# A change to a kernel

A Trainium2 kernel in Tile. Each change is traced through the code before it is run; then its result is given, and at the end why.

## The inputs

From the reference program:

~~~python
D_MODEL = 1024
BATCH = 1
SEQ = 1024
DEPTH = 1
HG_EXPAND = 128
HG_HEADS = D_MODEL // HG_EXPAND
HG_DK = HG_EXPAND
HG_DV = D_MODEL // HG_HEADS
HG_QK = HG_HEADS * HG_DK
HG_WIDTH = HG_HEADS * HG_DV
HG_CHUNK = 64
RET_HEADS = D_MODEL // 256
RET_DK = D_MODEL // RET_HEADS
RET_DV = 2 * RET_DK
RET_QK = RET_HEADS * RET_DK
RET_WIDTH = RET_HEADS * RET_DV
RET_CHUNK = 128
ROPE_BASE = 10000.0
D_FF = 4 * D_MODEL
DEEPNORM_ALPHA = (2 * DEPTH) ** 0.25
DEEPNORM_BETA = (8 * DEPTH) ** -0.25
LN_EPS = 1e-5
HEAD_NORM_EPS = 1e-6
ADA_SCALE = 0.1
IN_SIZES = (HG_QK, HG_QK, HG_WIDTH, HG_WIDTH,
            RET_QK, RET_QK, RET_WIDTH, RET_WIDTH,
            D_MODEL, D_MODEL)
IN_WIDTH = sum(IN_SIZES)
kernel_name = "hgrn2_retention_gated_hybrid_deepnorm_adaln"
_drawn_inputs = setup_inputs
def setup_inputs(seed: int = 0) -> dict:
    key = jax.random.key(seed)
    ks = jax.random.split(key, 20)
    f32 = jnp.float32
    def nrm(k, shape, scale):
        return jax.random.normal(k, shape, f32) * scale
    x = nrm(ks[0], (BATCH, SEQ, D_MODEL), 1.0)
    c = nrm(ks[1], (BATCH, D_MODEL), 1.0)
    positions = jnp.broadcast_to(jnp.arange(SEQ, dtype=jnp.int32), (BATCH, SEQ))
    lb_logits = nrm(ks[2], (DEPTH, HG_QK), 0.5)
    w_ada = nrm(ks[3], (DEPTH, D_MODEL, 6 * D_MODEL), ADA_SCALE * D_MODEL ** -0.5)
    b_ada = nrm(ks[4], (DEPTH, 6 * D_MODEL), 0.01)
    w_in = nrm(ks[5], (DEPTH, D_MODEL, IN_WIDTH), D_MODEL ** -0.5)
    w_pa = nrm(ks[6], (DEPTH, HG_WIDTH, D_MODEL), HG_WIDTH ** -0.5)
    w_pb = nrm(ks[7], (DEPTH, RET_WIDTH, D_MODEL), RET_WIDTH ** -0.5)
    w_o = nrm(ks[8], (DEPTH, D_MODEL, D_MODEL), DEEPNORM_BETA * D_MODEL ** -0.5)
    ln1_g = 1.0 + nrm(ks[9], (DEPTH, D_MODEL), 0.02)
    ln1_b = nrm(ks[10], (DEPTH, D_MODEL), 0.02)
    w_up = nrm(ks[11], (DEPTH, D_MODEL, D_FF), D_MODEL ** -0.5)
    b_up = nrm(ks[12], (DEPTH, D_FF), 0.02)
    w_down = nrm(ks[13], (DEPTH, D_FF, D_MODEL), DEEPNORM_BETA * D_FF ** -0.5)
    b_down = nrm(ks[14], (DEPTH, D_MODEL), 0.02)
    ln2_g = 1.0 + nrm(ks[15], (DEPTH, D_MODEL), 0.02)
    ln2_b = nrm(ks[16], (DEPTH, D_MODEL), 0.02)
    return {"x": x, "c": c, "positions": positions, "lb_logits": lb_logits,
            "w_ada": w_ada, "b_ada": b_ada, "w_in": w_in, "w_pa": w_pa, "w_pb": w_pb,
            "w_o": w_o, "ln1_g": ln1_g, "ln1_b": ln1_b, "w_up": w_up, "b_up": b_up,
            "w_down": w_down, "b_down": b_down, "ln2_g": ln2_g, "ln2_b": ln2_b}
def setup_inputs(seed=0):
    import zlib
    import numpy as np
    out = dict(_drawn_inputs(seed))
    spreads = {}
    factors = {'b_ada': 4.632,
     'ln1_g': 2.721,
     'ln1_b': 2.771,
     'b_up': 4.681,
     'b_down': 18.06,
     'ln2_g': 8.215,
     'ln2_b': 8.181}
    for name, (base, spread) in spreads.items():
        noise = np.random.default_rng([zlib.crc32(name.encode()), seed]).standard_normal(out[name].shape)
        drawn = base * np.exp(spread * noise) if base else spread * noise
        out[name] = __import__('jax').numpy.asarray(drawn.astype(out[name].dtype))
    for name, factor in factors.items():
        out[name] = (out[name] * factor).astype(out[name].dtype)
    return out
~~~

## The kernel

This version passes the check below. Parts that the changes do not touch are left out, as marked.

~~~python
# ... lines 1 to 5 stand in the diff
from concourse import mybir
F32 = mybir.dt.float32
F32R = mybir.dt.float32r
I32 = mybir.dt.int32
U8 = mybir.dt.uint8
AF = mybir.ActivationFunctionType
ALU = mybir.AluOpType
PSUM = bass.MemoryType.PSUM
DRAM = bass.MemoryType.DRAM
P = 128
T = 1024
D = 1024
KT = D // P
HH = 8
RH = 4
# ... lines 21 to 25 left out
C_HQ, C_HF, C_HI, C_HG = 0, 1024, 2048, 3072
C_RQ, C_RK, C_RV, C_RG = 4096, 5120, 6144, 8192
C_GA, C_GB = 10240, 11264
# ... lines 29 to 31 left out
K_ID, K_CAUSAL, K_THETA, K_VSC, K_OSC = 0, 128, 256, 257, 289
N_CONST = 321
DOWN_TAIL = 6
N_LARGE = 14
H_SIZES = (2, 8, 32)
N_MASK = P + 64 + 3 * 192
# ... lines 38 to 44 stand in the diff
    j = np.arange(P)[:, None]
    i = np.arange(P)[None, :]
# ... lines 47 to 67 left out
def weave(a, b, na, nb):
    da = db = False
    ia = ib = 0
    while not (da and db):
        if not da and (db or ia * nb <= ib * na):
            ia += 1
            da = next(a, a) is a
        elif not db:
            ib += 1
            db = next(b, b) is b
def drain(g):
    for _ in g:
        pass
# ... lines 81 to 84 left out
    def tile(self, shape, dtype=F32, **kw):
        n, size = math.prod(shape[1:]), 1 if dtype == U8 else 4
        full = -(-n * size // LINE) * LINE // size
        if full == n:
            return self.pool.tile(list(shape), dtype, **kw)
        t = self.pool.tile([shape[0], full], dtype, **kw)[:, :n]
        return t if len(shape) == 2 else t.rearrange("p (a b) -> p a b", a=shape[1])
class Trunk:
# ... lines 93 to 96 left out
        self.cb = {}
    def later(self, steps, fn):
        self.pend.append([steps, fn])
    def tick(self, flush=False):
        for p in self.pend:
            p[0] -= 1
        while self.pend and (flush or self.pend[0][0] <= 0):
            self.pend.pop(0)[1]()
    def uid(self, s):
        self.n += 1
        return f"{s}_{self.n}"
# ... lines 108 to 110 left out
    def ps(self, tag, shape=(P, 512)):
        bufs = {"d": 3, "a": 2, "b": 1, "c": 2}[tag]
        t = self.psum.tile([P, 512], F32, tag="ps_" + tag, bufs=bufs, name=self.uid("ps" + tag))
        return t[:shape[0], :shape[1]]
    def ut(self, dt=F32R, k=4):
        t = self.up.tile([P, 2048], dt, tag="U", bufs=N_LARGE, name=self.uid("U"))
        return t.rearrange("p (k t) -> p k t", k=k)
    def ublk(self, k, half):
        hi, lo = self.cb[("B11", "B12", "B21", "B22")[2 * (k // 4) + half]]
        return hi[:, k % 4], lo[:, k % 4]
    def split(self, hi, lo, src):
        self.nc.scalar.activation(hi, src, AF.Copy)
        self.nc.vector.tensor_tensor(lo, src, hi.bitcast(F32), op=ALU.subtract)
    def mm3(self, out, wh, wl, uh, ul, start, stop, more=False):
        mm = self.nc.tensor.matmul
        r = mm(out, wh, uh, start=start, stop=False, skip_group_check=more)
        mm(out, wh, ul, start=False, stop=False, skip_group_check=more)
        return r, mm(out, wl, uh, start=False, stop=stop, skip_group_check=more)
    def pieces(self, w, r0, c0):
        return [w[r0 + 512 * i:r0 + 512 * i + 512, c0:c0 + 256].rearrange("(k p) c -> p k c", p=P) for i in (0, 1)]
    def spec_T(self, w, r0, c0, key, place=("w", "w")):
        tiles = []
        for t in (0, 1):
            ops = []
            for i in (0, 1):
                src = (lambda a, t=t: a[:, :, t * P:(t + 1) * P])
                ops.append(((lambda d, i=i: d.rearrange("p (k c) -> p k c", k=8)[:, 4 * i:4 * i + 4, :]), i, src))
            tiles.append((key + (t,), place[t], ops))
        return self.pieces(w, r0, c0), tiles
    def spec_N(self, w, r0, c0, key):
        tiles = [(key + (i,), "w", [((lambda d: d.rearrange("p (k c) -> p k c", k=4)), i, (lambda a: a))]) for i in (0, 1)]
        return self.pieces(w, r0, c0), tiles
    def spec_1(self, ap, key, place="w"):
        return [ap], [(key, place, [((lambda d, a=ap: d if len(a.shape) == 2 else d.rearrange("p (k c) -> p k c", k=a.shape[1])), 0, (lambda a: a))])]
    def in_turn(self, a, b):
        (pa, ta), (pb, tb) = a, b
        tb = [(key, place, [(d, i + len(pa), s) for d, i, s in ops]) for key, place, ops in tb]
        return pa + pb, [ta[0], tb[0], ta[1], tb[1]]
    def specs_S(self, groups):
        V = self.nc.vector
        out, blocks = [], []
        for w, c0, key, inter in groups:
# ... lines 153 to 159 stand in the diff
            blocks.append({
                "A11": lambda r, blk=blk: blk(r[0], 0),
                "A12": lambda r, blk=blk: blk(r[1], 0),
                "A22": lambda r, blk=blk: blk(r[1], 1),
                "S1": lambda r, blk=blk, both=both: both("S1", blk(r[0], 1), blk(r[1], 1), ALU.add),
                "S2": lambda r, blk=blk, both=both, st=st: both("S2", st["S1"], blk(r[0], 0), ALU.subtract),
                "S3": lambda r, blk=blk, both=both: both("S3", blk(r[0], 0), blk(r[0], 1), ALU.subtract),
                "S4": lambda r, blk=blk, both=both, st=st: both("S4", blk(r[1], 0), st["S2"], ALU.subtract)})
        for g, (w, c0, key, inter) in enumerate(groups):
            tiles = [(key + ("A12",), "s", blocks[0]["A12"])] if g == 0 else []
            for b in ("A11", "S1", "S2", "S4", "S3"):
                tiles.append((key + (b,), "s", blocks[g][b]))
            out.append((self.pieces(w, 0, c0), tiles))
            tail = [(key + ("A22",), "s", blocks[g]["A22"])]
            if g + 1 < len(groups):
                nk = groups[g + 1][2]
# ... lines 176 to 184 stand in the diff
                if pcs in ("next", "here"):
                    b = base + (2 if pcs == "next" else 0)
# ... lines 187 to 195 stand in the diff
        self.w_phase = 0
        self.w_next = self.w_split = self.w_load = 0
# ... lines 198 to 203 left out
        t = self.wr.tile([P, 1024], F32, tag="raw", bufs=4, name=self.uid("raw"))
# ... lines 205 to 207 left out
    def _split_to(self, n):
        while self.w_split < min(n, len(self.w_tiles)):
            phase, key, place, ops, ids = self.w_tiles[self.w_split]
            if phase > self.w_phase:
                return
            self._load_to(max(ids) + 3)
            raws = [self.w_raw[i] for i in ids]
            if place == "raw":
                self.w_done[self.w_split] = raws
# ... lines 217 to 225 stand in the diff
            if place == "U":
                t = self.ut(k=2)
                hi, lo = t[:, 0], t[:, 1]
            else:
                hi = self.wp.tile([P, 1024], F32R, tag="wh", bufs=3, name=self.uid("wh"))
                lo = self.wp.tile([P, 1024], F32R, tag="wl", bufs=3, name=self.uid("wl"))
# ... lines 232 to 235 left out
    def W(self, key, k=8, ahead=2):
        assert self.w_tiles[self.w_next][1] == key, (self.w_tiles[self.w_next][1], key)
        place = self.w_tiles[self.w_next][2]
        self._split_to(self.w_next + 1 + ahead)
        r = self.w_done.pop(self.w_next)
        self.w_next += 1
        if place in ("raw", "s"):
            return r
        hi, lo = r
        v = (lambda x: x.rearrange("p (k c) -> p k c", k=k))
        return v(hi), v(lo)
    def dense_T(self, wh, wl, half, rhs=None, tag="d"):
        rhs = rhs or self.ublk
        pd = self.ps(tag)
# ... lines 250 to 254 left out
        hi, lo = self.ut(), self.ut()
        self.cb[name] = (hi, lo)
# ... lines 257 to 260 left out
        V = self.nc.vector
# ... lines 262 to 273 left out
        t4 = tp.tile([P, 4, 512], F32, tag="tf", bufs=1, name=self.uid("tf"))
# ... lines 275 to 280 left out
        wh, wl = self.W(key + (name,), ahead=4)
        uh, ul = self.cb[cb]
# ... lines 283 to 286 left out
    def keep(self, src):
        t = self.et()
        self.nc.scalar.activation(t, src, AF.Copy)
        return t
    def seven(self, groups):
        V = self.nc.vector
        Z = self.ps("c")
        self.product(Z, groups[0][0], "A12", "B21", True)
        for g, (key, use) in enumerate(groups):
            def put(m, half, bank, kept):
                t = self.et()
                V.tensor_tensor(t, bank, kept, op=ALU.add)
                use(m, half, t, False)
# ... lines 300 to 303 left out
            Y = self.ps("a")
# ... lines 305 to 308 left out
            x2 = self.keep(X)
            self.product(Y, key, "S4", "B22", False)
            put(0, 1, Y, x2)
            yield
            self.product(X, key, "S3", "T3", False)
            put(1, 1, X, x3)
            if g + 1 < len(groups):
                Z = self.ps("c")
                self.product(Z, groups[g + 1][0], "A12", "B21", True)
# ... lines 318 to 323 stand in the diff
        self.cst = cp.tile([P, N_CONST], F32, name="cst")
        crow = self.st.tile([8, P], F32, name="crow")
        nc.scalar.dma_start(crow, i["c"].rearrange("o (k p) -> (o k) p", p=P))
        nc.sync.dma_start(self.cst, i["k_const"])
        rows = self.st.tile([P, P], F32, name="rows")
# ... lines 329 to 333 left out
        self.ident = self.cst[:, K_ID:K_ID + P]
# ... lines 335 to 340 left out
        pc = self.ps("c", (P, 8))
        nc.tensor.transpose(pc, crow, self.ident[:8, :8])
        nc.vector.tensor_copy(c, pc)
        sg = self.small[:, 24:32]
        nc.scalar.activation(sg, c, AF.Sigmoid)
        self.cond = self.small[:, 32:40]
        nc.vector.tensor_tensor(self.cond, c, sg, op=ALU.mult)
# ... lines 348 to 351 left out
        nc, cp = self.nc, self.cp
        pc = self.ps("c", (P, P))
# ... lines 354 to 356 left out
        nc, cp = self.nc, self.cp
# ... lines 358 to 369 left out
        sc = self.cond[:, k:k + 1]
# ... lines 371 to 378 left out
        c0 = sec * 8 + k0
# ... lines 380 to 383 left out
        st = self.st
# ... lines 385 to 417 left out
            accs = [st.tile([P, nk * P], F32, tag="acc", bufs=4, name=self.uid("acc")) for _ in ws]
# ... lines 419 to 426 left out
        where = {k0 + j: (gi, j) for gi, (k0, nk) in enumerate(groups) for j in range(nk)}
# ... lines 428 to 444 left out
        banks = [[self.ps("d"), self.ps("d")], [self.ps("d"), self.ps("a")], [self.ps("a"), self.ps("b")]]
# ... lines 446 to 462 left out
        for j, ((wh, wl), bk) in enumerate(zip(wt, banks)):
# ... lines 464 to 469 left out
    def start_end(self, banks, combos):
# ... lines 471 to 478 left out
                sg = self.wp.tile([P, 512], F32, tag="gate", bufs=2, name=self.uid("gate"))
                nc.scalar.activation(sg, banks[m][hf], AF.Sigmoid)
                nc.gpsimd.dma_start(self.gb_d[m][:, hf * 512:hf * 512 + 512], sg)
        drain(combos)
# ... lines 483 to 491 left out
    def use_turned(self, dst):
        kept = {}
        def use(m, half, src, bank):
# ... lines 495 to 499 left out
            pe, po = kept[half], src
# ... lines 501 to 510 left out
        return use
    def reload(self):
        t = self.ut(F32)
        self.nc.sync.dma_start(t.rearrange("p k t -> p (k t)"), self.b12_d)
        yield from self.combine("B12", t)
    def h_dense(self, p):
# ... lines 517 to 523 stand in the diff
        nc = self.nc
        h = 2 * p + hd
        s = self.hst[p][hd]
        wh, wl = self.W((what, p, hd))
        if what == "hq":
            s["q"] = self.hq[hd]
# ... lines 530 to 532 left out
        for hf in (0, 1):
            sl = slice(hf * 512, hf * 512 + 512)
            pd = self.dense_T(wh, wl, hf)
            if what == "hf":
                nc.scalar.activation(s["f"][:, sl], pd, AF.Sigmoid)
                nc.scalar.activation(s["k"][:, sl], pd, AF.Sigmoid, scale=-1.0)
                nc.scalar.activation(s["f"][:, sl], s["f"][:, sl], AF.Identity,
                                     scale=self.omlb[:, h:h + 1], bias=self.lb[:, h:h + 1])
                nc.vector.tensor_scalar(s["k"][:, sl], s["k"][:, sl], self.omlb[:, h:h + 1], None, op0=ALU.mult)
            else:
                sg = self.hp.tile([P, 512], F32, tag="sg", bufs=2, name=self.uid("sg"))
                nc.scalar.activation(sg, pd, AF.Sigmoid)
                pr, sr = (a.rearrange("p (b two) -> p two b", two=2) for a in (pd, sg))
                nc.vector.tensor_tensor(s["q"][:, 0:2, hf * 256:hf * 256 + 256], pr, sr, op=ALU.mult)
# ... lines 547 to 565 stand in the diff
        s = self.hst[p][hd]
        q, f, k, v = s["q"], s["f"], s["k"], s["v"]
        S = [self.hS[(2 * h + hf) % len(self.hS)] for hf in (0, 1)]
        V = nc.vector
# ... lines 570 to 572 left out
        for bk in range(4):
            pa = self.ps("a", (P, 384)).rearrange("p (c w b) -> p c w b", c=2, w=3)
# ... lines 575 to 583 left out
        X = self.hX
# ... lines 585 to 591 left out
        for ln, sz in enumerate(H_SIZES):
            B = T // (4 * sz)
# ... lines 594 to 596 left out
            D2 = self.hp.tile([P, 2 * B], F32, tag=f"D{2 * ln + 1}", bufs=1, name=self.uid("D"))
            D4 = self.hp.tile([P, B], F32, tag=f"D{2 * ln + 2}", bufs=1, name=self.uid("D"))
# ... lines 599 to 627 left out
        for hf in (0, 1):
# ... lines 629 to 649 left out
                    ns = self.hp.tile([P, P], F32, tag="st", bufs=2, name=self.uid("st"))
# ... lines 651 to 666 left out
    def h_out(self, h, hf, ob, g):
        nc = self.nc
        pb = self.ps("b")
# ... lines 670 to 672 left out
        nc.vector.tensor_tensor(ot, pb, g, op=ALU.mult)
        nc.gpsimd.dma_start(self.oh_d[h][:, hf * 512:hf * 512 + 512], ot)
    def h_pair_rec(self, p):
        for hd in (0, 1):
            for _ in self.h_rec(p, hd):
                self.tick()
                yield
        while p == 3 and self.pend:
            self.tick()
            yield
    def gate_proj(self, what, dst, ms):
        nc = self.nc
        for m in ms:
# ... lines 686 to 692 stand in the diff
    def h_merge(self):
        nc = self.nc
        o = []
        for e in range(KT):
            t = self.wr.tile([P, 1024], F32, tag="raw", bufs=4, name=self.uid("ohr"))
            nc.sync.dma_start(t, self.oh_d[e])
            o.append(self.ut(k=2))
            self.split(o[e][:, 0], o[e][:, 1], t)
        yield
        rhs = lambda k, half: (o[k][:, 0, half * 512:half * 512 + 512], o[k][:, 1, half * 512:half * 512 + 512])
        for m in range(KT):
# ... lines 704 to 710 stand in the diff
                nc.gpsimd.dma_start(self.y1_d[m][:, sl], sg)
                yield
    def rotary(self):
        nc = self.nc
        V = nc.vector
# ... lines 716 to 732 left out
        W = 256
# ... lines 734 to 738 left out
        for s in range(T // W):
# ... lines 740 to 756 left out
            nc.scalar.activation(self.sin[:, cs], a, AF.Sin)
            nc.scalar.activation(y, a, AF.Sin, scale=0.5)
            V.tensor_tensor(y, y, y, op=ALU.mult)
            V.tensor_scalar(self.cos[:, cs], y, -2.0, 1.0, op0=ALU.mult, op1=ALU.add)
            yield
# ... lines 762 to 890 stand in the diff
        b6, mv, rs = stat[:, 0:6], stat[:, 8:10], stat[:, 12:13]
        V.bn_stats(b6, of)
        V.bn_aggr(mv, b6)
        V.tensor_scalar(rs, mv[:, 1:2], HEAD_EPS, None, op0=ALU.add)
        nc.gpsimd.tensor_tensor(rs, rs, self.mhalf[:, :1], op=ALU.pow)
        V.tensor_scalar(of, of, mv[:, 0:1], rs, op0=ALU.subtract, op1=ALU.mult)
        self.later(4, lambda: self.r_out(h, n, of))
    def r_out(self, h, n, of):
        nc = self.nc
        pb = self.ps("a")
        for e in range(4):
            nc.tensor.transpose(pb[:, e * P:(e + 1) * P], of[:, e * P:(e + 1) * P], self.ident)
        ot = self.rt("ot", (P, 4, P), 2)
        nc.scalar.activation(ot, pb.rearrange("p (e t) -> p e t", e=4), AF.Copy)
# ... lines 905 to 911 stand in the diff
            self.later(3, lambda: self.ada_cols(acc, sec, 2 * g, 2, 1.0 if sec == S_SCALE2 else 0.0, self.ps("a", (P, 2))))
        else:
            self.later(3, lambda: self.ada_row(acc, sec, g))
    def ada_row(self, acc, sec, g):
        nc = self.nc
        pr = self.ps("a", (1, 256))
        nc.tensor.matmul(pr, self.ones, acc, start=True, stop=True)
# ... lines 919 to 924 left out
        on, rg = (self.wr.tile([P, T], F32, tag="raw", bufs=4, name=self.uid(c)) for c in ("onr", "rgr"))
# ... lines 926 to 928 left out
        for hf in (0, 1):
# ... lines 930 to 934 left out
        nc, V = self.nc, self.nc.vector
        wh, wl = self.W(key, k=4, ahead=ahead)
# ... lines 937 to 962 left out
        nc, V = self.nc, self.nc.vector
# ... lines 964 to 968 left out
    def out_proj(self):
        nc, V, i = self.nc, self.nc.vector, self.i
        op = self.op
        s2, h2 = self.mod[:, S_SCALE2 * 8:S_SCALE2 * 8 + 8], self.mod[:, S_SHIFT2 * 8:S_SHIFT2 * 8 + 8]
# ... lines 973 to 979 stand in the diff
        def coefs():
            AB = op.tile([P, 16], F32, name="u2AB")
            A, B = AB[:, 0:8], AB[:, 8:16]
            V.tensor_tensor(A, self.cols[:, B_G1:B_G1 + 8], s2, op=ALU.mult)
            V.tensor_tensor(B, self.cols[:, B_B1:B_B1 + 8], s2, op=ALU.mult)
            V.tensor_tensor(B, B, h2, op=ALU.add)
# ... lines 986 to 998 left out
            yh = self.wp.tile([P, 8, P], F32R, tag="wh", bufs=3, name=self.uid("yh"))
            yl = self.wp.tile([P, 8, P], F32R, tag="wl", bufs=3, name=self.uid("yl"))
# ... lines 1001 to 1033 left out
        drain(self.u2)
    def out_second(self, t, z, A, B, RA, RB):
        nc, V = self.nc, self.nc.vector
        hf, tl = t // 4, t % 4
        ts = slice(tl * P, (tl + 1) * P)
# ... lines 1039 to 1050 left out
        V.tensor_tensor(zp, z, RA, op=ALU.mult)
        V.tensor_tensor(zp, zp, RB, op=ALU.add)
# ... lines 1053 to 1063 left out
    def use_square(self, j, tile, last):
        V = self.nc.vector
        h = {}
        def use(m, half, src, bank):
# ... lines 1068 to 1077 left out
                h["S3"] = tile()
                V.tensor_tensor(h["S3"], h[(0, 0)], t, op=ALU.subtract)
                self.keep_h(j, "S3", h["S3"])
            elif name == "L22":
                s1, s2 = h[(1, 0)], tile()
# ... lines 1083 to 1085 left out
                self.keep_h(j, "S2", s2)
                h["S2"] = s2
            if (m, half) == last:
                s4 = tile()
                V.tensor_tensor(s4, h[(0, 1)], h["S2"], op=ALU.subtract)
                self.keep_h(j, "S4", s4)
# ... lines 1092 to 1098 stand in the diff
                use(m, half, self.dense_T(*wt[m], half), True)
    def down_seven(self):
        nc, V, i = self.nc, self.nc.vector, self.i
        fp = self.fp
        banks = {"Y": [self.ps(c) for c in "aacc"], "X": [self.ps(c) for c in "dddb"]}
        J = FT // 2
# ... lines 1105 to 1110 left out
        T2 = [t2[j // 4][:, j % 4] for j in range(J)]
        loaded, parts, raws = {}, {}, {}
# ... lines 1113 to 1124 left out
            tmp = lambda: self.hp.tile([P, 512], F32, tag="tf", bufs=2, name=self.uid("tf"))
# ... lines 1126 to 1157 left out
        lo, up = slice(0, 512), slice(512, 1024)
        consts = {}
        def first_part(t, cs, bank=None):
# ... lines 1161 to 1173 left out
        def keep(bank, t, cs):
            nc.scalar.activation(rows[t][:, cs], bank, AF.Copy)
        def add(bank, t, cs):
            V.tensor_tensor(rows[t][:, cs], rows[t][:, cs], bank, op=ALU.add)
# ... lines 1178 to 1221 left out
def build(ctx, tc, ins, out):
# ... lines 1223 to 1225 left out
    k.cp = k.pool("const", "left")
    k.wr = k.pool("raw", "left")
    k.psum = k.pool("psum", space=PSUM)
    k.dp = k.pool("dram", space=DRAM)
# ... lines 1230 to 1235 stand in the diff
             for j in range(FT // 2)]
    k.b12_d = k.dp.tile([P, 2048], F32, name="b12_d")
    k.z2_d = [k.dp.tile([P, D], F32, name=f"z2_d{t}") for t in range(8)]
    k.g_d = {s: k.dp.tile([1, D], F32, name=f"g_d{s}") for s in (S_GATE1, S_GATE2)}
    w_in = ins["w_in"]
    kept = []
# ... lines 1242 to 1252 left out
    for h in range(RH):
        kept.append((("rq", h), C_RQ + 256 * h, k.use_turned(k.rq_d[h])))
        kept.append(light.pop(0))
        kept.append((("rk", h), C_RK + 256 * h, k.use_turned(k.rk_d[h])))
        kept.append(light.pop(0))
    first = [k.spec_T(w_in, 0, C_GB + 256 * m, ("gb", m)) for m in (0, 1)]
    plain = []
# ... lines 1260 to 1278 stand in the diff
                w = ins["w_pb"][512 * h:512 * h + 512, 256 * mp:256 * mp + 256].rearrange("(k p) c -> p k c", p=P)
                plain.append(k.spec_1(w, ("pb", h, mp, hv)))
                if h == RH - 1:
                    kk = 4 * hv + mp
                    plain.append(k.spec_1(ins["w_o"][kk * P:(kk + 1) * P, :], ("wo", kk), "U"))
# ... lines 1284 to 1287 left out
    two = lambda j, cs: wd[256 * j:256 * j + 256, cs].rearrange("(k p) c -> p k c", p=P)
    lo, up = slice(0, 512), slice(512, 1024)
    for st in range(3):
        for j in range(FT // 2):
            pcs = {0: [two(j, lo)],
# ... lines 1293 to 1299 stand in the diff
            k.wp = k.pool("w0", "left", sx)
            with ExitStack() as s:
# ... lines 1302 to 1307 stand in the diff
            k.ev = k.pool("ev", "left", se)
            k.rp = k.pool("rot", "left", se)
# ... lines 1310 to 1316 stand in the diff
    k.w_phase = 2
    with ExitStack() as s:
        k.hp = k.pool("h", "right", s)
        drain(k.reload())
        X = k.ut(F32)
        k.hS = [X[:, j].rearrange("p (c i) -> p c i", c=4) for j in range(4)]
        for t in k.hS:
            tc.nc.gpsimd.memset(t, 0.0)
        k.hX = k.ut(F32, 2)
        k.hq = [k.up.tile([P, 2048], F32, tag="U", bufs=N_LARGE, name=f"hq{j}")[:, :1536].rearrange("p (w b) -> p w b", w=3)
# ... lines 1327 to 1342 stand in the diff
        y0 = [k.ut(F32) for _ in (0, 1)]
        y1 = k.yp.tile([P, 8, 512], F32, name="y1")
        k.y = [lambda q: y0[q], lambda q: y1[:, 4 * q:4 * q + 4]]
        with ExitStack() as s:
            k.mp = k.pool("m", "right", s)
            for h in range(RH):
                os = [k.r_merge_gate(h, e) for e in range(4)]
                for hv in ((0,), (1,)) if h == RH - 1 else ((0, 1),):
                    for mp in range(4):
                        final = hv == (1,) and mp == 3
                        k.r_merge_acc(h, mp, os, hv, ("pb", h, mp, hv[0]), 0 if final else 2)
                        if h == RH - 1:
                            k.wo.append(k.W(("wo", 4 * hv[0] + mp), k=1, ahead=0 if final else 2))
        k.u2f = {}
        with ExitStack() as s:
            k.op = k.pool("op", "right", s)
            k.out_proj()
# ... lines 1360 to 1365 stand in the diff
            k.up_plain()
            drain(k.combos(k.u2f, k.tp))
        sw.close()
        k.hp = k.pool("hparts", "left")
        with ExitStack() as se:
            k.ev = k.pool("ev2", "left", se)
            k.e_bufs = 14
            drain(k.seven(ups))
# ... lines 1374 to 1382 left out
    def put(name, a):
        a = np.ascontiguousarray(a)
        arrays[f"in_{name}"] = a
        aps[name] = nc.dram_tensor(f"in_{name}", a.shape, mybir.dt.from_np(a.dtype), kind="ExternalInput").ap()
# ... lines 1387 to 1391 left out
    cst, mask = constants()
# ... lines 1393 to 1400 left out
~~~

## The check

Each version is built for the chip and then run in the instruction-level simulator with its race detector on. The run must end, and the outputs must be finite and agree with the reference within bounds. A version can fail by a data race, a semaphore race, a deadlock, NaN or inf, wrong values, a read of memory that it has not written, or a refusal by the build. The simulator fills memory that was never written with NaN and refuses most reads of bytes that still belong to an earlier tile. Tile gives a tile its slot at its first write; tiles of one tag take their slots in the order in which the code first writes them, while other ready work may be reordered; a deadlock over slots is found when the kernel is built. The race detector takes semaphore waits and drains, with what follows from them, as order. Queue order serves between TensorE's matmuls and transposes, except in the row-tile case below; on another engine it does not order a compute instruction's write after an earlier compute instruction's read, whatever the distance. It also counts as data races, when nothing orders them, two engines on one PSUM bank and 32-partition quadrant, reads included; two matmuls from different row tiles of one tiling mode into one bank and quadrant; and two Pool instructions in which different Q7 cores both read or both write the same 16 partitions, the cores being counted from each operand's start partition. A wait on an engine's compute instruction covers its earlier compute instructions. Most reads of SBUF or PSUM bytes last written under another tensor's name are refused, padding included.

## Change 1, to the kernel above

~~~diff
--- before.py
+++ after.py
@@ -1,5 +1,6 @@
 import math
 from contextlib import ExitStack
+from itertools import chain
 import numpy as np
 import concourse.bass as bass
 import concourse.tile as tile
@@ -38,7 +39,7 @@
 N_MASK8 = P + 64 + 3 * 384
 ADA_ORDER = [(s, g) for s in (S_GATE2, S_GATE1, S_SCALE2, S_SHIFT2) for g in range(4)]
 H_DEFER = (3, 8)
-H_ORDER = ((("hq", 0), ("hq", 1), ("hf", 0), ("hf", 1), ("hi", 0)), (("hi", 0), ("hq", 0), ("hf", 0), ("hq", 1), ("hf", 1)))
+H_ORDER = ((("hi", 0), ("hq", 0), ("hq", 1), ("hf", 0), ("hf", 1)), (("hi", 0), ("hq", 0), ("hf", 0), ("hq", 1), ("hf", 1)))
 def constants():
     c = np.zeros((P, N_CONST), np.float32)
     c[:, K_ID:K_ID + P] = np.eye(P, dtype=np.float32)
@@ -153,7 +154,7 @@
             blk = (lambda a, t, inter=inter: a[:, :, t::2] if inter else a[:, :, t * P:(t + 1) * P])
             st = {}
             def both(name, a, b, op, st=st):
-                t = self.sp.tile([P, 4, P], F32, tag="s", bufs=4, name=self.uid("s"))
+                t = self.sp.tile([P, 512], F32, tag="s", bufs=self.s_bufs, name=self.uid("s")).rearrange("p (k c) -> p k c", k=4)
                 V.tensor_tensor(t, a, b, op=op)
                 st[name] = t
                 return t
@@ -176,9 +177,35 @@
                 out.append(("next", (nk + ("A12",), "s", blocks[g + 1]["A12"])))
             out.append(("here", tail[0]))
         return out
+    def specs_N7(self, w, c0, key):
+        V = self.nc.vector
+        out, kept = [], {}
+        pc = lambda i, q, c: w[512 * i + 256 * q:512 * i + 256 * q + 256, c0 + 512 * c:c0 + 512 * c + 512].rearrange("(k p) c -> p k c", p=P)
+        def pair(a, b, op, to=None):
+            t = to if to is not None else self.sp.tile([P, 512], F32, tag="s", bufs=self.s_bufs, name=self.uid("s"))
+            V.tensor_tensor(t, a, b, op=op)
+            return t
+        def s1(kk):
+            def f(r):
+                kept[kk] = pair(r[0][:, kk % 2], r[1][:, kk % 2], ALU.add)
+                return kept[kk]
+            return f
+        makes = (("A12", ((1, 0),), lambda kk: lambda r: r[0][:, kk % 2]),
+                 ("A11", ((0, 0),), lambda kk: lambda r: r[0][:, kk % 2]),
+                 ("S1", ((0, 1), (1, 1)), s1),
+                 ("S2", ((0, 0),), lambda kk: lambda r: pair(kept[kk], r[0][:, kk % 2], ALU.subtract, kept[kk])),
+                 ("S4", ((1, 0),), lambda kk: lambda r: pair(r[0][:, kk % 2], kept[kk], ALU.subtract)),
+                 ("S3", ((0, 0), (0, 1)), lambda kk: lambda r: pair(r[0][:, kk % 2], r[1][:, kk % 2], ALU.subtract)),
+                 ("A22", ((1, 1),), lambda kk: lambda r: r[0][:, kk % 2]))
+        for name, where, make in makes:
+            for q in (0, 1):
+                out.append(([pc(i, q, c) for i, c in where],
+                            [(key + (name, kk), "s", make(kk)) for kk in (2 * q, 2 * q + 1)]))
+        return out
     def build_stream(self, phases, early):
         self.w_tiles = []
         self.w_pcs = []
+        named = {}
         for phase, specs in enumerate(phases):
             base = 0
             for pcs, tiles in specs:
@@ -187,9 +214,15 @@
                     key, place, ops = tiles
                     self.w_tiles.append((phase, key, place, ops, [b, b + 1]))
                     continue
+                if pcs == "again":
+                    key, place, ops = tiles
+                    b = named[key[:-1]]
+                    self.w_tiles.append((phase, key, place, ops, [b, b + 1]))
+                    continue
                 base = len(self.w_pcs)
                 self.w_pcs += pcs
                 for key, place, ops in tiles:
+                    named[key[:-1]] = base
                     self.w_tiles.append((early.get(key, phase), key, place, ops, list(range(base, base + len(pcs)))))
         self.w_raw = {}
         self.w_done = {}
@@ -217,9 +250,12 @@
                 self.w_split += 1
                 continue
             if place == "s":
-                hi = self.sp.tile([P, 4, P], F32R, tag="bh", bufs=6, name=self.uid("bh"))
-                lo = self.sp.tile([P, 4, P], F32R, tag="bl", bufs=6, name=self.uid("bl"))
-                self.split(hi, lo, ops(raws))
+                hi = self.sp.tile([P, 512], F32R, tag="bh", bufs=6, name=self.uid("bh"))
+                lo = self.sp.tile([P, 512], F32R, tag="bl", bufs=6, name=self.uid("bl"))
+                src = ops(raws)
+                if len(src.shape) == 3:
+                    hi, lo = (a.rearrange("p (k c) -> p k c", k=4) for a in (hi, lo))
+                self.split(hi, lo, src)
                 self.w_done[self.w_split] = (hi, lo)
                 self.w_split += 1
                 continue
@@ -318,6 +354,42 @@
             self.product(X, key, "A22", "T4", False)
             use(1, 0, X, True)
             yield
+    def natural(self, key, put):
+        V = self.nc.vector
+        Y, X = [self.ps(c) for c in "aacc"], [self.ps(c) for c in "dddb"]
+        z, x2, p5 = [], [], []
+        def add(bank, kept, t, c):
+            V.tensor_tensor(kept, bank, kept, op=ALU.add)
+            put(t, c, kept)
+        for name, cb, banks, first in (("A12", "B21", Y, True), ("A11", "B11", X, True), ("S1", "T1", Y, True),
+                                       ("S2", "T2", X, False), ("S4", "B22", Y, False), ("S3", "T3", X, False),
+                                       ("A22", "T4", X, False)):
+            uh, ul = self.cb[cb]
+            for kk in range(4):
+                wh, wl = self.W(key + (name, kk), ahead=5)
+                for t in range(4):
+                    ts = slice(t * P, t * P + P)
+                    self.mm3(banks[t], uh[:, kk, ts], ul[:, kk, ts], wh, wl, first and kk == 0, kk == 3, more=not first)
+                yield
+            for t in range(4):
+                if name == "A12":
+                    z.append(self.keep(Y[t]))
+                elif name == "A11":
+                    add(X[t], z[t], t, 0)
+                elif name == "S1":
+                    p5.append(self.keep(Y[t]))
+                elif name == "S2":
+                    x2.append(self.keep(X[t]))
+                elif name == "S4":
+                    add(Y[t], x2[t], 4 + t, 0)
+                elif name == "S3":
+                    add(X[t], p5[t], 4 + t, 1)
+                else:
+                    put(t, 1, self.keep(X[t]))
+    def put_rows(self, dst, c0):
+        def put(t, c, src):
+            self.nc.gpsimd.dma_start(dst[t * P:(t + 1) * P, c0 + 512 * c:c0 + 512 * c + 512], src)
+        return put
     def consts(self):
         nc, i = self.nc, self.i
         cp = self.cp
@@ -517,7 +589,7 @@
         self.hst[p] = [dict(), dict()]
         for what, hd in H_ORDER[p > 0]:
             if what == "hi":
-                yield from self.h_values(p)
+                self.h_values(p)
             else:
                 yield from self.h_cols(p, what, hd)
     def h_cols(self, p, what, hd):
@@ -547,19 +619,9 @@
             yield
     def h_values(self, p):
         nc = self.nc
-        w = [self.W(("hi", p, 0), k=4), self.W(("hi", p, 1), k=4)]
         v = self.hv[p % 2]
         self.hst[p][0]["v"] = self.hst[p][1]["v"] = v
-        for t in range(8):
-            pd = self.ps("d", (P, 256))
-            for k in range(KT):
-                wh, wl = w[k // 4]
-                tk = slice(t % 4 * P, (t % 4 + 1) * P)
-                uh, ul = self.ublk(k, t // 4)
-                self.mm3(pd, uh[:, tk], ul[:, tk], wh[:, k % 4], wl[:, k % 4], k == 0, k == KT - 1)
-            nc.scalar.activation(v[:, t, :], pd, AF.Copy)
-            if t % 2 == 1:
-                yield
+        nc.sync.dma_start(v, self.hi_d[:, 256 * p:256 * p + 256].rearrange("(t p) c -> p t c", p=P))
     def h_rec(self, p, hd):
         nc = self.nc
         h = 2 * p + hd
@@ -686,7 +748,7 @@
             wh, wl = self.W((what, m // 2, m % 2))
             for hf in (0, 1):
                 pd = self.dense_T(wh, wl, hf)
-                sg = self.hp.tile([P, 512], F32, tag="gate", bufs=2, name=self.uid("gate"))
+                sg = self.wp.tile([P, 512], F32, tag="gate", bufs=2, name=self.uid("gate"))
                 nc.scalar.activation(sg, pd, AF.Sigmoid)
                 nc.gpsimd.dma_start(dst[m][:, hf * 512:hf * 512 + 512], sg)
                 yield
@@ -704,7 +766,7 @@
             wh, wl = self.W(("pa", m // 2, m % 2))
             for hf in (0, 1):
                 sl = slice(hf * 512, hf * 512 + 512)
-                sg = self.rt("t", (P, 512), 4)
+                sg = self.rt("sga", (P, 512), 2)
                 nc.sync.dma_start(sg, self.ga_d[m][:, sl])
                 pd = self.dense_T(wh, wl, hf, rhs)
                 nc.vector.tensor_tensor(sg, pd, sg, op=ALU.mult)
@@ -762,129 +824,89 @@
     def rt(self, tag, shape, bufs, dt=F32):
         return self.rp.tile(list(shape), dt, tag="r_" + tag, bufs=bufs, name=self.uid(tag))
     def r_qk(self, h):
-        nc, V = self.nc, self.nc.vector
-        st = self.rst[h] = {"q": [], "k": [], "kn": []}
-        qh, ql = self.ut(), self.ut()
+        nc = self.nc
+        st = self.rst[h] = {}
+        q, k = (self.ut(F32, 2) for _ in (0, 1))
+        for t, src in ((k, self.rk_d), (q, self.rq_d)):
+            nc.sync.dma_start(t, src[h].rearrange("(e p) t -> p e t", p=P))
         nh, nl = self.ut(), self.ut()
+        st["q"], st["kn"], st["s"] = q, [], []
         for hf in (0, 1):
-            sl = slice(hf * 512, hf * 512 + 512)
-            for what in ("rq", "rk"):
-                res, t = [], []
-                for e in (0, 1):
-                    t.append(self.rt("t", (P, 512), 4))
-                    nc.sync.dma_start(t[e], (self.rq_d if what == "rq" else self.rk_d)[h][e * P:(e + 1) * P, sl])
-                    if what == "rq":
-                        hi, lo = qh[:, 2 * hf + e], ql[:, 2 * hf + e]
-                    else:
-                        hi, lo = (self.rt(c, (P, 512), 2, F32R) for c in ("rkh", "rkl"))
-                    self.split(hi, lo, t[e])
-                    res.append((hi, lo))
-                if what == "rk":
-                    for cp in (0, 1):
-                        pb = self.ps("a")
-                        for c in (0, 1):
-                            for e in (0, 1):
-                                cc = 2 * cp + c
-                                nc.tensor.transpose(pb[:, c * 256 + e * P:c * 256 + (e + 1) * P], t[e][:, cc * P:(cc + 1) * P], self.ident)
-                        n = 2 * hf + cp
-                        self.split(nh[:, n], nl[:, n], pb)
-                        st["kn"].append(tuple(a[:, n].rearrange("p (c d) -> p c d", c=2) for a in (nh, nl)))
-                    st["k"].append(res)
-                    self.r_scores(h, hf)
-                else:
-                    st["q"].append(res)
-                yield
-    def r_scores(self, h, hf):
+            for n in (2 * hf, 2 * hf + 1):
+                pb = self.ps("a")
+                for c in (0, 1):
+                    for e in (0, 1):
+                        cc = 2 * n + c
+                        nc.tensor.transpose(pb[:, c * 256 + e * P:c * 256 + (e + 1) * P], k[:, e, cc * P:(cc + 1) * P], self.ident)
+                self.split(nh[:, n], nl[:, n], pb)
+                st["kn"].append(tuple(a[:, n].rearrange("p (c d) -> p c d", c=2) for a in (nh, nl)))
+            self.r_scores(h, hf, q, k)
+            yield
+    def r_scores(self, h, hf, q, k):
         nc = self.nc
-        st = self.rst[h]
-        k, q = st["k"][hf], st["q"][hf]
         pa = self.ps("a")
         prev = None
         for c in range(4):
-            cs = slice(c * P, (c + 1) * P)
+            ts = slice(hf * 512 + c * P, hf * 512 + (c + 1) * P)
             for e in (0, 1):
-                f, l = self.mm3(pa[:, cs], k[e][0][:, cs], k[e][1][:, cs], q[e][0][:, cs], q[e][1][:, cs], e == 0, e == 1)
+                l = nc.tensor.matmul(pa[:, c * P:(c + 1) * P], k[:, e, ts], q[:, e, ts], start=e == 0, stop=e == 1)
                 if e == 0 and prev is not None:
-                    self.behind(f, prev)
+                    self.behind(l, prev)
             prev = l
-        sf = self.rt("t", (P, 4, P), 4)
+        sf = self.rt("t", (P, 4, P), 2)
         nc.vector.tensor_tensor(sf, pa.rearrange("p (c i) -> p c i", c=4),
                                 self.cst[:, K_CAUSAL:K_CAUSAL + P].unsqueeze(1).to_broadcast([P, 4, P]), op=ALU.mult)
         sh, sl = self.rt("sh", (P, 4, P), 2, F32R), self.rt("sl", (P, 4, P), 2, F32R)
         self.split(sh, sl, sf)
-        st.setdefault("s", []).append((sh, sl))
+        self.rst[h]["s"].append((sh, sl))
     def behind(self, a, b):
         self.tc.add_manual_dep(a.ins, b.ins.name, mybir.DependencyInfo(mybir.DependencyClass.NoSync, mybir.DependencyReason.DATA),
                                reason="accumulation groups of one bank in turn")
-    def r_v(self, h, t, w, to=None):
+    def r_v(self, h, n):
         nc = self.nc
-        pd = self.ps("d", (P, 256))
-        tk = slice(t % 4 * P, (t % 4 + 1) * P)
-        for k in range(KT):
-            wh, wl = w[k // 4]
-            uh, ul = self.ublk(k, t // 4)
-            self.mm3(pd, uh[:, tk], ul[:, tk], wh[:, k % 4], wl[:, k % 4], k == 0, k == KT - 1)
-        hi, lo = to or (self.rt("vh", (P, 256), 3, F32R), self.rt("vl", (P, 256), 3, F32R))
-        sc = self.cst[:, K_VSC + h * 8 + t:K_VSC + h * 8 + t + 1]
-        nc.scalar.activation(hi, pd, AF.Copy, scale=sc)
-        nc.vector.scalar_tensor_tensor(lo, pd, sc, hi.bitcast(F32), op0=ALU.mult, op1=ALU.subtract)
+        v = self.rt("v", (P, 512), 3)
+        nc.sync.dma_start(v, self.rv_d[n * P:(n + 1) * P, 512 * h:512 * h + 512])
+        hi, lo = self.rt("vh", (P, 512), 2, F32R), self.rt("vl", (P, 512), 2, F32R)
+        sc = self.cst[:, K_VSC + h * 8 + n:K_VSC + h * 8 + n + 1]
+        nc.scalar.activation(hi, v, AF.Copy, scale=sc)
+        nc.vector.scalar_tensor_tensor(lo, v, sc, hi.bitcast(F32), op0=ALU.mult, op1=ALU.subtract)
         return hi, lo
     def r_head(self, h):
         nc, V = self.nc, self.nc.vector
-        w = [self.W(("rv", h, 0, 0), k=4), self.W(("rv", h, 0, 1), k=4)]
-        if h == 0:
-            t = self.ut(k=8)
-            early = [self.r_v(h, n, w, (t[:, 2 * n], t[:, 2 * n + 1])) for n in range(4)]
-        else:
-            early = [self.r_v(h, n, w) for n in (0, 1)]
+        mm = nc.tensor.matmul
+        v = self.r_v(h, 0)
         yield from self.r_qk(h)
         st = self.rst[h]
-        mm = nc.tensor.matmul
         of = [a[:, n] for a in (self.ut(F32), self.ut(F32)) for n in range(4)]
-        for b in (0, 1):
-            if b == 1:
-                w = [self.W(("rv", h, b, 0), k=4), self.W(("rv", h, b, 1), k=4)]
-            bs = slice(b * 256, b * 256 + 256)
-            G = [self.ps("c", (P, 256)), self.ps("c", (P, 256))]
-            gs = None
-            v = early if b == 0 else [self.r_v(h, 0, w)]
-            for n in range(8):
-                if n < 7:
-                    if n + 1 == len(v):
-                        v.append(self.r_v(h, n + 1, w))
-                else:
-                    for sec, g in ADA_ORDER[4 * h + 2 * b:4 * h + 2 * b + 2]:
-                        self.ada_group(sec, g)
-                vh, vl = v[n]
-                hf, c = n // 4, n % 4
-                cs = slice(c * P, (c + 1) * P)
-                ns = None
-                if n < 7:
-                    kh, kl = st["kn"][n // 2]
-                    ns = []
-                    for e in (0, 1):
-                        es = slice(e * P, (e + 1) * P)
-                        for i, (l, r) in enumerate(((kh, vh), (kl, vh), (kh, vl))):
-                            mm(G[e], l[:, n % 2, es], r, start=n == 0 and i == 0, stop=i == 2, skip_group_check=n > 0)
-                        gh, gl = self.rt(f"gh{e}", (P, 256), 2, F32R), self.rt(f"gl{e}", (P, 256), 2, F32R)
-                        self.split(gh, gl, G[e])
-                        ns.append((gh, gl))
-                po = self.ps("b", (P, 256))
-                sh, sl = st["s"][hf]
-                pairs = [(sh[:, c, :], vh), (sl[:, c, :], vh), (sh[:, c, :], vl)]
-                if n > 0:
-                    for e in (0, 1):
-                        qh, ql = st["q"][hf][e]
-                        gh, gl = gs[e]
-                        pairs += [(qh[:, cs], gh), (ql[:, cs], gh), (qh[:, cs], gl)]
-                for i, (l, r) in enumerate(pairs):
-                    mm(po, l, r, start=i == 0, stop=i == len(pairs) - 1)
-                gs = ns
-                nc.scalar.activation(of[n][:, bs], po, AF.Copy, scale=self.cst[:, K_OSC + h * 8 + n:K_OSC + h * 8 + n + 1])
-                if b == 1:
-                    self.r_norm(h, n, of[n])
-                self.tick()
-                yield
+        G = [self.ps("c"), self.ps("c")]
+        gs = None
+        for n in range(8):
+            vh, vl = v
+            hf, c = n // 4, n % 4
+            if n < 7:
+                v = self.r_v(h, n + 1)
+                ns = []
+                kh, kl = st["kn"][n // 2]
+                for e in (0, 1):
+                    es = slice(e * P, (e + 1) * P)
+                    for i, (l, r) in enumerate(((kh, vh), (kl, vh), (kh, vl))):
+                        mm(G[e], l[:, n % 2, es], r, start=n == 0 and i == 0, stop=i == 2, skip_group_check=n > 0)
+                    ns.append(self.rt("g", (P, 512), 4))
+                    nc.scalar.activation(ns[e], G[e], AF.Copy)
+            po = self.ps("b")
+            sh, sl = st["s"][hf]
+            self.mm3(po, sh[:, c, :], sl[:, c, :], vh, vl, True, n == 0)
+            if n > 0:
+                for e in (0, 1):
+                    mm(po, st["q"][:, e, n * P:(n + 1) * P], gs[e], start=False, stop=e == 1)
+            gs = ns
+            nc.scalar.activation(of[n], po, AF.Copy, scale=self.cst[:, K_OSC + h * 8 + n:K_OSC + h * 8 + n + 1])
+            self.r_norm(h, n, of[n])
+            if n % 2 == 1:
+                sec, g = ADA_ORDER[4 * h + n // 2]
+                self.ada_group(sec, g)
+            self.tick()
+            yield
     def r_norm(self, h, n, of):
         nc, V = self.nc, self.nc.vector
         stat = self.rt("stat", (P, 16), 2)
@@ -905,7 +927,7 @@
         nc.gpsimd.dma_start(self.or_d[h].rearrange("(e p) t -> p e t", p=P)[:, :, n * P:(n + 1) * P], ot)
     def ada_group(self, sec, g):
         raws = self.W(("ada", sec, g))
-        acc = self.rp.tile([P, 256], F32, tag="adacc", bufs=4, name=self.uid("acc"))
+        acc = self.rp.tile([P, 256], F32, tag="adacc", bufs=2, name=self.uid("acc"))
         for k in range(KT):
             self.ada_step(acc, raws[k // 4][:, k % 4, :], k, k == 0)
         if sec in (S_SHIFT2, S_SCALE2):
@@ -973,7 +995,7 @@
         g1 = self.row(op, self.g_d[S_GATE1], "g1")
         xts = []
         def x_rows(t):
-            xts.append(op.tile([P, D], F32, tag="xt", bufs=2, name=self.uid("xt")))
+            xts.append(self.wr.tile([P, D], F32, tag="raw", bufs=4, name=self.uid("xt")))
             nc.sync.dma_start(xts[t], i["x"][t * P:(t + 1) * P, :])
         x_rows(0)
         x_rows(1)
@@ -1092,7 +1114,9 @@
         return use
     def up_plain(self):
         wt = [self.W(("up", 0, t)) for t in (0, 1)]
-        tile = lambda: self.tp.tile([P, 512], F32, tag="relu", bufs=4, name=self.uid("relu"))
+        places = iter("rrrgggr")
+        tile = lambda: (self.tp.tile([P, 512], F32, tag="relu", bufs=3, name=self.uid("relu")) if next(places) == "r" else
+                        self.wp.tile([P, 512], F32, tag="gate", bufs=2, name=self.uid("relu")))
         use = self.use_square(0, tile, (1, 1))
         for half in (0, 1):
             for m in (0, 1):
@@ -1230,6 +1254,8 @@
     dt = lambda name, n, rows=P: [k.dp.tile([rows, T], F32, name=f"{name}{j}") for j in range(n)]
     k.oh_d, k.hg_d = dt("oh_d", HH), dt("hg_d", HH)
     k.or_d, k.rg_d = dt("or_d", RH, 512), dt("rg_d", RH, 512)
+    k.hi_d = k.dp.tile([T, D], F32, name="hi_d")
+    k.rv_d = k.dp.tile([T, 2 * D], F32, name="rv_d")
     k.rq_d, k.rk_d = dt("rq_d", RH, 256), dt("rk_d", RH, 256)
     k.ga_d, k.gb_d, k.y1_d = dt("ga_d", KT), dt("gb_d", KT), dt("y1_d", KT)
     k.h_d = [{c: k.dp.tile([P, 512], F32, name=f"h_d{j}{c}") for c in ("L11", "L12", "L22", "S1", "S2", "S3", "S4")}
@@ -1260,19 +1286,18 @@
     for p in range(4):
         q = k.spec_T(w_in, 0, C_HQ + 256 * p, ("hq", p), ("w" if p else "U", "w"))
         f = k.spec_T(w_in, 0, C_HF + 256 * p, ("hf", p))
-        i = k.spec_N(w_in, 0, C_HI + 256 * p, ("hi", p))
-        plain += [q, f, i] if p == 0 else [i, k.in_turn(q, f)]
+        plain += [q, f] if p == 0 else [k.in_turn(q, f)]
     for m in (2, 3):
         plain.append(k.spec_T(w_in, 0, C_GB + 256 * m, ("gb", m)))
-    for h in range(RH):
-        for b in (0, 1):
-            plain.append(k.spec_N(w_in, 0, C_RV + 512 * h + 256 * b, ("rv", h, b)))
-            for s, g in ADA_ORDER[4 * h + 2 * b:4 * h + 2 * b + 2]:
-                c0 = s * D + 256 * g
-                pcs = [ins["w_ada"][512 * i:512 * i + 512, c0:c0 + 256].rearrange("(k p) c -> p k c", p=P) for i in (0, 1)]
-                plain.append((pcs, [(("ada", s, g), "raw", None)]))
-    for m in range(4):
-        plain.append(k.spec_T(ins["w_pa"], 0, 256 * m, ("pa", m)))
+    for n in range(16):
+        s, g = ADA_ORDER[n]
+        c0 = s * D + 256 * g
+        pcs = [ins["w_ada"][512 * i:512 * i + 512, c0:c0 + 256].rearrange("(k p) c -> p k c", p=P) for i in (0, 1)]
+        plain.append((pcs, [(("ada", s, g), "raw", None)]))
+        if n % 2 == 1:
+            m = n // 2
+            pcs, tiles = k.spec_T(ins["w_pa"], 0, 256 * (m // 2), ("pa", m // 2))
+            plain.append((pcs, tiles[:1]) if m % 2 == 0 else ("again", tiles[1]))
     for h in range(RH):
         for hv in (0, 1) if h == RH - 1 else (0,):
             for mp in range(4):
@@ -1293,7 +1318,12 @@
                    1: [wd[256 * j:256 * j + P, :], wd[256 * j + P:256 * j + 256, up]],
                    2: [two(j, up), wd[256 * j + P:256 * j + 256, lo]]}[st]
             rest.append((pcs, [(("dn", st, j), "raw", None)]))
-    sevens = k.specs_S([(w_in, c0, key, key[0] in ("rq", "rk")) for key, c0, _ in kept])
+    wide = [(("hi",), C_HI, k.put_rows(k.hi_d, 0)), (("rv", 0), C_RV, k.put_rows(k.rv_d, 0)),
+            (("rv", 1), C_RV + D, k.put_rows(k.rv_d, D))]
+    sevens = []
+    for key, c0, _ in wide:
+        sevens += k.specs_N7(w_in, c0, key)
+    sevens += k.specs_S([(w_in, c0, key, key[0] in ("rq", "rk")) for key, c0, _ in kept])
     k.build_stream([first, sevens, plain, rest], {("hq", 0, 0): 1})
     with ExitStack() as sb:
         with ExitStack() as sx:
@@ -1302,6 +1332,7 @@
                 k.st = k.pool("start", "right", s)
                 begun = k.start()
             k.sp = k.pool("s", "right", sb)
+            k.s_bufs = 6
             k.w_phase = 1
             k.start_end(*begun)
         with ExitStack() as se:
@@ -1310,7 +1341,8 @@
             k.e_bufs = 12
             k.cos = k.rp.tile([P, T], F32, name="cos")
             k.sin = k.rp.tile([P, T], F32, name="sin")
-            weave(k.seven([(key, use) for key, _, use in kept]), k.rotary(), 23, 4)
+            weave(chain(*(k.natural(key, put) for key, _, put in wide)), k.rotary(), 84, 4)
+            drain(k.seven([(key, use) for key, _, use in kept]))
     k.hst = {}
     sw = ExitStack()
     k.wp = k.pool("w", "left", sw)
@@ -1327,16 +1359,25 @@
                 for j in (0, 1)]
         k.hv = [k.ut(F32, 8) for _ in (0, 1)]
         drain(k.h_dense(0))
+        gb = k.gate_proj("gb", k.gb_d, range(4, KT))
         for p in range(4):
-            nxt = k.h_dense(p + 1) if p < 3 else k.gate_proj("gb", k.gb_d, range(4, KT))
-            weave(nxt, k.h_pair_rec(p), 12 if p < 3 else 8, 36 if p < 3 else 80)
+            if p < 3:
+                weave(k.h_dense(p + 1), k.h_pair_rec(p), 8, 36)
+            else:
+                weave((next(gb) for _ in range(4)), k.h_pair_rec(p), 4, 60)
     k.rst = {}
     with ExitStack() as s:
         k.rp = k.pool("r", "right", s)
-        for h in range(RH):
-            drain(k.r_head(h))
-        for _ in k.h_merge():
-            k.tick()
+        drain(gb)
+        merge, heads = k.h_merge(), chain(*(k.r_head(h) for h in range(RH)))
+        next(merge)
+        for n in range(10 * RH):
+            next(heads)
+            if n % 10 in (5, 7, 9) or n % 10 == 3 and n > 10:
+                next(merge)
+        drain(merge)
+        drain(heads)
+        k.tick(True)
     k.wo = []
     with ExitStack() as sy:
         k.yp = k.pool("y", "right", sy)
@@ -1360,6 +1401,7 @@
     with ExitStack() as sh:
         k.w_phase = 3
         k.sp = k.pool("s2", "right", sh)
+        k.s_bufs = 4
         with ExitStack() as s:
             k.tp = k.pool("tf", "right", s)
             drain(k.second_parts(1))
~~~

### Trace

1. The hunks, in order.
 - Import of `chain`; `H_ORDER[0]` puts `hi` first.
 - `both`: tile `[P,512]`, tag `s`, `bufs=self.s_bufs`.
 - `specs_N7`: 28 stream tiles per 1024-column group, with raw pieces `[P,2,512]`.
 - `build_stream`: `named` and `"again"`.
 - `_split_to`: 2-D `bh`/`bl`, rearranged for 3-D sources.
 - `natural`/`put_rows`: all 8 PSUM banks, output to DRAM.
 - `h_dense`/`h_values`: a DMA from `hi_d`.
 - `gate_proj`: `gate` moves to `wp`; `h_merge`: tag `sga`.
 - `r_qk`, `r_scores`, `r_v`, `r_head`: fp32 q, k, state; 512-wide values; `adacc` 4 to 2.
 - `xt` moves to tag `raw`; `up_plain` tiles are split over `relu` and `gate`.
 - `build`: `hi_d`, `rv_d`, the new plain stream, weaves, and merge interleaved with heads.

2. Are the `natural` products the right seven? `makes` gives A12=(k-half 1, col 0), A11=(0,0), S1=(0,1)+(1,1), S2=S1−A11, S4=A12−S2, S3=A11−A21, the transposed-weight blocks. Y starts with A12·B21 and is kept in `z`; X starts with A11·B11, and `z+X` is put at (t,0). Y restarts with S1·T1 (`p5`); X+=S2·T2 (`x2`); Y+=S4·B22 plus `x2` goes to (4+t,0); X+=S3·T3 plus `p5` goes to (4+t,1); X+=A22·T4 goes to (t,1). This is the order and pairing of `seven`, and every output quadrant is written once.

3. PSUM flags there: one group per bank, `start` at `first and kk == 0`. S2, S4, S3 and A22 continue with no start. The bits stay set because no other matmul touches that bank, and the ACT copy changes none (the Trainium skill, PSUM). Banks aacc/dddb total 8, each pool tag at its own `bufs`; `seven` takes `c` only later.

4. Stream order for `natural`: `specs_N7` emits name, q, kk = 2q, 2q+1; the reader asks name, kk 0..3. The assert in `W` matches. `bh` has 6 slots and `ahead=5`: at `W(n)` tile n+5 takes the slot of n−1, whose matmuls are already issued. `s` has 6: four `kept` plus two S4; S4 kk=2 needs a slot, and `kept[0]` was last read by S4 kk=0. The in-place `kept[kk]` for S2 overwrites after S1's split in program order, a dependency on one tile. Raw: S1 uses 2 pieces and loads 2 ahead, exactly 4. Yields are 28 × 3 = 84.

5. `et` tiles: 12 slots; at the peak `p5` and `x2` hold 8 while `z` drains by DMA. The A22 copies follow released ones. No cycle appears.

6. Who writes `hi_d` and `rv_d` before the read? `put` covers rows t·128, t=0..7, and columns 0..1023 (`hi`), 0..1023 and 1024..2047 (`rv`). `h_values` reads `256*p`, `r_v` reads `512*h`; all of it is written, under the same DRAM tiles, in an earlier phase. `v` is `[P,8,256]`, the shape of `hv`.

7. `h_dense` order: p=0 asks hq0, hq1, hf0, hf1, and plain gives q, f; p>0 asks hq0, hf0, hq1, hf1, and plain gives `in_turn`. `gb` yields 8: 4 in the weave, 4 in the `drain(gb)`. Its keys m=2,3 follow in the stream.

8. Heads against merge. A head yields 2 + 8 = 10. Ada falls at indices 3, 5, 7, 9. The stream is A0, A1, p0, A2, A3, p1, and so on. First head: index 3 A0; 5 A1 then merge `W(pa,0,0)`; 7 A2 and its second half; 9 A3 then `W(pa,0,1)`. Second head, index 13: A4 and the second half; 15: A5, `W(pa,1,0)`. At n=39: A15, then m=7. The calls number 3+4·3=15; the sixteenth half comes from `drain(merge)`. The order holds to the end.

9. Raw slots under `"again"`: could pa's pieces b, b+1, held across A2 and A3, starve four slots? They hold two; A2's two are released by its `ada_step`, giving room for A3. The second split is issued at `W(A2)` and needs only b, b+1, a `wh` slot and a `wl` slot, one of three each. At entry to the phase the stream has loaded A0 and A1 with p0 queued, and `ohr` queues behind p0. A0 and A1 need only `cond` and two `adacc` tiles, so they can run, free four slots, and let p0 and then all `ohr` pass. No arrow returns from them to `ohr`.

10. `U` slots, 14: `o` takes 8; k, q, `nh`, `nl` 4; `of` 2: total 14. The matrices of `cb` end with `gb`, and the h tiles with `h_rec`. For the next head: old k, q, nh and nl are finished; the first `of` is released when `r_out` of n=3 fires at n=6; the second when n=7 fires in the next head's n=2, before its first write at n=4.

11. `adacc` with 2: the entry of n=1 stands behind `r_out` of n=1, so it fires at n=4; the third acc is written at n=5. That of n=3 fires at n=6, before n=7. Across heads, n=5's fires at the next n=0. It fits. The last ones are flushed by `k.tick(True)` inside the pool's scope.

12. `r_head` details: `v` and `vh` of n+1 are made while n's are still used, two live, `bufs=2`; `g` holds two old and two new, 4. `G[e]` takes both `c` banks, with start only at n=0. `po`: `mm3` with start, then fp32 matmuls without; both accumulate in fp32. In `r_scores` four groups share a bank; each start would clear the bits of an open one, but `behind(l, prev)` keeps them in turn, and a finished group loses only bits, not data. Operands are fp32 128×128 and 128×512, within one bank.

13. `xt` in `raw`: the last stream split before `out_proj` can load two pieces ahead, which stay. Two slots remain, equal to the old `bufs=2`. `up_plain`: seven names for L11, L21, S3, L12, L22, S2, S4; the third `gate` tile needs L22 released. The sum `s1` in place precedes S2 as far as the printed lines go; part of `use_square` is left out.

14. Space: `r` falls from about 48 to 46 KiB, while `wp` gains 4; `h` loses those 4; `op` loses 8; `s` gains 4 beside `ev` and `rot`. The total cannot be formed from the printed lines.

15. Weighing: no step ended in a fault. The riskiest new access is the second read of pa's raw pieces through `"again"`, with four slots; it closes on `self.w_tiles.append((phase, key, place, ops, [b, b + 1]))` holding only two of them and the split waiting on nothing newer. What remains open is space and the left-out lines of `use_square`. The forecast is a pass.

Verdict before the run: it passes the check (chance of passing: 76 in 100).

### Result

The version passed the check.

## Why change 1 passed

A near version deadlocked:

~~~text
DeadlockException: Deadlock detected!
Tile relu_2736_14410 (needed by I-14411, InstTensorTensor from kernel.py::1101) is waiting for a slot of tag 'relu' of pool 'tf' (bufs=3); all of that tag's slots are held by relu_2731_14349, relu_2733_14378, relu_2735_14407.
Tile U_3259_16951 (needed by I-16952, InstActivation from kernel.py::123) is waiting for a slot of tag 'U' of pool 'u' (bufs=14); all of that tag's slots are held by U_2691_14066, U_2692_14067, U_2713_14258, U_2714_14259, U_2720_14300, U_2721_14301, U_2741_14452, U_2742_14453, U_2744_14465, U_2745_14466, U_2746_14471, U_2747_14472, U_2748_14477, U_2749_14478.
[cut]
~~~

From that version to this one:

~~~diff
--- before.py
+++ after.py
@@ -1115,5 +1115,7 @@
     def up_plain(self):
         wt = [self.W(("up", 0, t)) for t in (0, 1)]
-        tile = lambda: self.tp.tile([P, 512], F32, tag="relu", bufs=3, name=self.uid("relu"))
+        places = iter("rrrgggr")
+        tile = lambda: (self.tp.tile([P, 512], F32, tag="relu", bufs=3, name=self.uid("relu")) if next(places) == "r" else
+                        self.wp.tile([P, 512], F32, tag="gate", bufs=2, name=self.uid("relu")))
         use = self.use_square(0, tile, (1, 1))
         for half in (0, 1):
~~~

The place most likely to break is slot lifetime in `up_plain`. `use_square` keeps `h[(0, 0)]` for S3 and, likely, for S2 (that line is left out), `h[(1, 0)]` for S1 and `h[(0, 1)]` for S4.

In the near version all seven tiles had tag `relu` with `bufs=3`. The message shows relu_2736, needed by I-14411, waiting while relu_2731, relu_2733 and relu_2735 hold every slot. Counted from the hunk headers, its line is likely `V.tensor_tensor(h["S3"], h[(0, 0)], t, op=ALU.subtract)`. The holders are then likely `h[(0, 0)]`, `h[(0, 1)]` and `t`, taken as `h[(1, 0)]`; the line storing it is left out. All three have later readers that wait for L22 or S2, further tiles of the same tag that need slots themselves, so the fourth tile can never get a slot.

The deciding rule, from the code and message, is that a slot frees only after its tile's last use, read or write. The kernel before the change had `bufs=4` there.

`iter("rrrgggr")` puts the fourth, fifth and sixth tiles in `gate`, `bufs=2`: S3, L22, S2. S2 can take S3's slot once stored. The last `r`, S4, can take `h[(0, 0)]`'s slot after its last reader, likely S2. `wp` is still open, since `sw.close()` comes later.

The U_3259 wait is likely a consequence; the report is cut.

On a chip. No chip run of this version is shown, and a pass in the simulator leaves that open.

The trace in hindsight. The forecast was right. Step 13 holds the lines that the near version turns on, though step 15 named `"again"` as the riskiest: it reached the `relu`/`gate` split but did not say why three `relu` slots alone fail.

Step 13 is false in "L11, L21, S3, L12": the message has three tiles held before the S3 write, so S3 is likely fourth, after `h[(0, 1)]`. Its "needs L22 released" is false too: S3's release also frees a `gate` slot.

Step 12 is false in "`v` and `vh` ... `bufs=2`": `v` has 3.

Step 13 rested on left-out lines of `use_square`; step 14 formed no space total. The pass settles both for this build, along with the `"again"` raw slots in step 9.

To carry over. When a tag's `bufs` is cut or its tiles are spread over two tags, list the tiles in first-write order and count, at each new tile, those with a reader still to come that is the new tile's write or waits for it or for a tile of its tag behind it; that count plus one must fit the slots.
